# A change to a kernel

A Trainium2 kernel in Tile. Each change is traced through the code before it is run; then its result is given, and at the end why.

## The inputs

From the reference program:

~~~python
D_MODEL = 1024
BATCH = 1
SEQ = 1024
DEPTH = 1
N_ATTN_HEADS = 8
HEAD_DIM = 64
ATTN_WIDTH = N_ATTN_HEADS * HEAD_DIM
CONV_GROUPS = 8
CONV_WIDTH = 512
CONV_K = 3
D_FF = 4 * D_MODEL
PLE_DIM = 256
Q_BLOCK = 128
EPS = 1e-6
SPLIT_SIZES = (ATTN_WIDTH, ATTN_WIDTH, ATTN_WIDTH, CONV_WIDTH, CONV_WIDTH, CONV_WIDTH, D_MODEL, D_MODEL)
SPLIT_POINTS = tuple(int(v) for v in np.cumsum(SPLIT_SIZES)[:-1])
D_IN = sum(SPLIT_SIZES)
DEPTH_2 = 2
N_MEM = 256
BLOCK_Q = 128
MIX_WIDTH = D_MODEL
MEM_WIDTH = D_MODEL // 4
MAIN_WIDTH = MIX_WIDTH - MEM_WIDTH
MEM_HEADS = 4
MEM_DIM = MEM_WIDTH // MEM_HEADS
MLA_V = 64
MLA_HEADS = MAIN_WIDTH // MLA_V
MLA_NOPE = 64
MLA_ROPE = 32
MLA_QK = MLA_NOPE + MLA_ROPE
Q_LORA = 384
KV_LORA = 256
ROPE_THETA = 10000.0
MAX_POS_OFFSET = 4096
FOX_DIM = 64
FOX_HEADS = MAIN_WIDTH // FOX_DIM
N_A = (DEPTH_2 + 1) // 2
N_B = DEPTH_2 // 2
A_IN = Q_LORA + KV_LORA + MLA_ROPE + MEM_WIDTH + MIX_WIDTH
_drawn_inputs = setup_inputs
def setup_inputs(seed=0):
    out = dict(first_inputs(seed))
    for name, value in second_inputs(seed + 1).items():
        if name != "x":
            out[name + "_2"] = value
    return out
def setup_inputs(seed=0):
    import zlib
    import numpy as np
    out = dict(_drawn_inputs(seed))
    spreads = {}
    factors = {'g_ple': 8.0,
     'norm_pre_2': 5.145,
     'norm_post_2': 7.744,
     'mem_norm_2': 8.0,
     'q_norm_a_2': 8.0,
     'kv_norm_a_2': 8.0}
    for name, (base, spread) in spreads.items():
        noise = np.random.default_rng([zlib.crc32(name.encode()), seed]).standard_normal(out[name].shape)
        drawn = base * np.exp(spread * noise) if base else spread * noise
        out[name] = __import__('jax').numpy.asarray(drawn.astype(out[name].dtype))
    for name, factor in factors.items():
        out[name] = (out[name] * factor).astype(out[name].dtype)
    return out
~~~

## The kernel

This version passes the check below. Parts that the changes do not touch are left out, as marked.

~~~python
import math
from contextlib import ExitStack
import concourse.bass as bass
import concourse.tile as tile
from concourse import mybir
from concourse._compat import with_exitstack
F32 = mybir.dt.float32
F32R = mybir.dt.float32r
BF16 = mybir.dt.bfloat16
I32 = mybir.dt.int32
AF = mybir.ActivationFunctionType
ALU = mybir.AluOpType
AX = mybir.AxisListType
PSUM = bass.MemoryType.PSUM
DRAM = bass.MemoryType.DRAM
P = 128
S = 1024
D = 1024
H = 512
NT = S // P
# ... lines 21 to 23 left out
class Net:
    def __init__(self, ctx, tc, a):
        self.tc, self.nc, self.a = tc, tc.nc, a
        nc = self.nc
        self.const = ctx.enter_context(tc.tile_pool(name="const", bufs=1))
        self.w = ctx.enter_context(tc.tile_pool(name="w", bufs=2))
        self.wx, self.wn = None, 0
        self.sm = ctx.enter_context(tc.tile_pool(name="sm", bufs=6))
        self.dram = ctx.enter_context(tc.tile_pool(name="dram", bufs=1, space=DRAM))
# ... lines 33 to 47 left out
    def mask(self, out, keep):
# ... lines 49 to 52 left out
        with self.tc.tile_pool(name="mk", bufs=1) as mk:
# ... lines 54 to 65 left out
    def dense(self, st):
        self.wx = st.enter_context(self.tc.tile_pool(name="wx", bufs=4))
        st.callback(lambda: setattr(self, "wx", None))
    def split_w(self, src, n, name="w"):
        nc = self.nc
        pool, tag = self.w, "w"
        if self.wx is not None:
            self.wn += 1
            if self.wn % 3:
                pool, tag = self.wx, "wx"
        raw = self.w.tile([P, n], F32, name=f"{name}_raw", tag="wraw")
        nc.sync.dma_start(out=raw, in_=src)
        hi = pool.tile([P, n], F32R, name=f"{name}_hi", tag=f"{tag}_hi")
        lo = pool.tile([P, n], F32R, name=f"{name}_lo", tag=f"{tag}_lo")
        nc.scalar.activation(out=hi, in_=raw, func=AF.Copy)
        nc.gpsimd.tensor_tensor(out=lo, in0=raw, in1=hi.bitcast(F32), op=ALU.subtract)
        return hi, lo
    def split(self, hi, lo, src, scale=None):
        nc = self.nc
        if scale is None:
            nc.scalar.activation(out=hi, in_=src, func=AF.Copy)
            nc.vector.tensor_tensor(out=lo, in0=src, in1=hi.bitcast(F32), op=ALU.subtract)
        else:
            nc.scalar.activation(out=hi, in_=src, func=AF.Copy, scale=scale)
            nc.vector.scalar_tensor_tensor(out=lo, in0=src, scalar=scale, in1=hi.bitcast(F32),
# ... lines 91 to 98 left out
    def proj_T(self, out, w, wcol, act, kts, half, a0=0):
        lo_, hi_ = half * H, half * H + H
        self.mm3(out, [((w[0][:, wcol(k)], w[1][:, wcol(k)]),
                        (act[0][:, a0 + k, lo_:hi_], act[1][:, a0 + k, lo_:hi_])) for k in range(kts)])
    def bcast(self, pool, src, n, name, tag=None):
        t = pool.tile([P, n], F32, name=name, tag=tag or name)
        self.nc.sync.dma_start(out=t, in_=src.broadcast_to([P, n]))
# ... lines 106 to 125 left out
    def sumsq(self, src, junk, name="ss"):
        ss = self.sm.tile([P, 1], F32, name=name, bufs=None if name == "ss" else 1)
        self.nc.scalar.activation(out=junk, in_=src, func=AF.Square, accum_out=ss)
        return ss
    def norm(self, x, g, xn):
        r = self.rstd(self.sumsq(x, xn), x.shape[-1])
        self.nc.vector.scalar_tensor_tensor(out=xn, in0=x, scalar=r, in1=g, op0=ALU.mult, op1=ALU.mult)
    def transpose_split(self, xn, pst, t, hi, lo, nk, k0):
        nc = self.nc
        for b in range(0, nk, 4):
            m = min(4, nk - b)
            tp = pst.tile([P, H], F32, name="tp", tag="T")
            for j in range(m):
                nc.tensor.transpose(tp[:, j * P:(j + 1) * P], xn[:, (b + j) * P:(b + j + 1) * P], self.ident)
            v = tp[:, :m * P].rearrange("p (k t) -> p k t", k=m)
            self.split(hi[:, k0 + b:k0 + b + m, t * P:(t + 1) * P], lo[:, k0 + b:k0 + b + m, t * P:(t + 1) * P], v)
    def norm_T(self, x, g, pool, pst, t, hi, lo, bufs=None):
        xn = pool.tile([P, D], F32, name="xn", bufs=bufs)
        self.norm(x, g, xn)
        self.transpose_split(xn, pst, t, hi, lo, 8, 0)
    def attn_item(self, A, it):
        nc = self.nc
        c, off = it["chunk"], it["head"]
        for j in range(4):
# ... lines 150 to 156 stand in the diff
            else:
                s = A["ps_s"].tile([P, S], F32, name="s_ps", tag="S2", bufs=A["sb"][1])
            qs = slice(i * P, (i + 1) * P)
            for k0 in range(0, npad, H):
                k1 = min(npad, k0 + H)
                k1 = max(k1, k0 + 256)
                sl = slice(k0, k1)
                diag = it["kind"] == "stick" and k0 <= i * P < k1
                ops = [(x[:, qs], y[:, sl]) for x, y in it["qk"]]
                for n, (x, y) in enumerate(ops):
                    nc.tensor.matmul(s[:, sl], lhsT=x, rhs=y, start=(n == 0),
                                     stop=(n == len(ops) - 1 and not diag))
                if diag:
                    nc.tensor.matmul(s[:, i * P:(i + 1) * P], lhsT=self.identb, rhs=self.mask_lt,
                                     start=False, stop=True)
            if it["kind"] == "stick":
                keep = A["tmp"].tile([P, S], F32, name="keep")
                rr = A["tmp"].tile([P, S + 1], F32, name="rr")
                nc.scalar.activation(out=keep[:, :nk], in_=s[:, :nk], func=AF.Sigmoid, scale=-1.0)
                nc.scalar.activation(out=p[:, :nk], in_=s[:, :nk], func=AF.Sigmoid)
# ... lines 177 to 198 left out
    def row_sums(self, A, it):
# ... lines 200 to 203 left out
        if A["gain"] != 1.0:
            nc.vector.tensor_scalar(out=rs, in0=rs, scalar1=A["gain"], scalar2=None, op0=ALU.mult)
        row = self.dram.tile([1, H], F32, name="row_sums", bufs=4)
        nc.sync.dma_start(out=row.rearrange("o (j p) -> p (o j)", p=P), in_=rs)
        if b == 0:
            it["rows"][c] = A["pp"].tile([P, H], F32, name="rows", tag=f"rows{c}", bufs=1)
        nc.sync.dma_start(out=it["rows"][c][b * 64:(b + 1) * 64, :], in_=row.broadcast_to([64, H]))
    def attn_out(self, A, it):
# ... lines 212 to 214 left out
        o = A["ps_o"].tile([P, H], F32, name="o_ps", tag="O")
# ... lines 216 to 218 left out
        late = []
        for k in range(nkt):
            j0 = 0 if it["nk"] else max(0, k - 4 * c)
            tp = A["ps_t"].tile([P, H], F32, name="tp_at", tag="T")
# ... lines 223 to 225 left out
            ph = A["pp"].tile([P, H], F32R, name="ph", tag="ph", bufs=3)
            pl = A["pp"].tile([P, H], F32R, name="pl", tag="pl", bufs=3)
            self.split(ph[:, q0:], pl[:, q0:], tp[:, q0:])
            late.append((k, q0, ph, pl))
            if len(late) > 2:
                av(*late.pop(0))
            if k % 2 == 1:
                yield
        for x in late:
            av(*x)
        b = it["head"] % 2
        if b == 0:
            it["opair"][c] = A["pp"].tile([P, H], F32, name="opair", tag=f"opair{c}", bufs=1)
# ... lines 239 to 247 left out
    def qk_evac(self, ps, half, T, what, scale=None, n=H):
# ... lines 249 to 251 left out
        def hi(dst, src):
            nc.scalar.activation(out=dst, in_=src, func=AF.Copy, scale=1.0 if scale is None else scale)
        def lo(dst, src, h):
            if scale is None:
                nc.vector.tensor_tensor(out=dst, in0=src, in1=h.bitcast(F32), op=ALU.subtract)
            else:
                nc.vector.scalar_tensor_tensor(out=dst, in0=src, scalar=scale, in1=h.bitcast(F32),
                                               op0=ALU.mult, op1=ALU.subtract)
        if what == "q":
            hi(T["qa"][a, sl], ps[a, :])
            hi(T["qb"][b, sl], ps[b, :])
            lo(T["qa"][b, sl], ps[a, :], T["qa"][a, sl])
            lo(T["qb"][a, sl], ps[b, :], T["qb"][b, sl])
        else:
            hi(T["ka"][a, sl], ps[a, :])
            hi(T["kb"][b, sl], ps[b, :])
            lo(T["kl"][a, sl], ps[a, :], T["ka"][a, sl])
            lo(T["kl"][b, sl], ps[b, :], T["kb"][b, sl])
            nc.sync.dma_start(out=T["ka"][b, sl].bitcast(F32), in_=T["ka"][a, sl].bitcast(F32))
            nc.sync.dma_start(out=T["kb"][a, sl].bitcast(F32), in_=T["kb"][b, sl].bitcast(F32))
    def v_evac(self, A, ps, T, half, n=H):
        nc = self.nc
        vt = A["qk"].tile([P, H], F32, name="vt", tag="vt", bufs=1)
        nc.scalar.activation(out=vt[:, :n], in_=ps, func=AF.Copy)
        m = n // P
        tp = A["ps_t"].tile([P, H], F32, name="tp_v", tag="T")
        for j in range(m):
            nc.tensor.transpose(tp[:, j * P:(j + 1) * P], vt[:, j * P:(j + 1) * P], self.ident)
        src = tp[:, :n].rearrange("p (k h d) -> p k h d", k=m, h=2)
        dst = T["v"][:, half * 4:half * 4 + m]
        for h in range(2):
            self.split(dst[:, :, h, 0, :], dst[:, :, h, 1, :], src[:, :, h, :])
    def ps_proj(self, A):
        if A["early"]:
# ... lines 286 to 292 stand in the diff
        T["v"] = q.tile([P, 8, 2, 2, 64], F32R, name=f"v_{p}", tag="v")
        return T
    def pair_items(self, T, kind, mask, scale, done, extra=None, nk=None):
        items = []
        opair, rows = {}, {}
        for h in range(2):
            x = "qa" if h == 0 else "qb"
            r = slice(0, 64) if h == 0 else slice(64, 128)
            ops = [(T[x], T["ka" if h == 0 else "kb"]), (T[x][r], T["kl"][r])]
            if extra is not None:
                ops = [extra[h]] + ops
            masked = mask(h) if mask else None
            for c in range(2):
                items.append(dict(head=h, chunk=c, kind=kind, mask=masked, scale=scale, nk=nk, qk=ops,
                                  v=(lambda k, h=h: T["v"][:, k, h, :, :].rearrange("p a d -> p (a d)")),
                                  opair=opair, rows=rows, p={}, done=done))
# ... lines 309 to 323 stand in the diff
        ia = ib = 0
        da = db = False
        while not (da and db):
            if not da and (db or ia * nb <= ib * na):
                if next(a, StopIteration) is StopIteration:
                    da = True
                ia += 1
            elif not db:
                if next(b, StopIteration) is StopIteration:
                    db = True
                ib += 1
    def run_pairs(self, A, producers, items_of, extra=None):
        n = len(producers)
        for _ in producers[0][1]():
            pass
        A["early"] = False
        pend = None
# ... lines 341 to 346 stand in the diff
            def attn(last):
                nonlocal pend
                for it in items:
                    g1 = self.attn_item(A, it)
                    g2 = self.attn_out(A, pend) if pend is not None else iter(())
                    per = 1 if pend is None or pend["chunk"] == 0 or pend["nk"] else 2
                    for _ in g1:
                        yield
                        for _ in range(per):
                            if next(g2, StopIteration) is not StopIteration:
                                yield
                    for _ in g2:
                        yield
                    pend = it
                if last:
                    for _ in self.attn_out(A, pend):
                        yield
            self.merge(attn(p == n - 1), 24 if items[0]["nk"] else 32, chain(dense), max(1, sum(d[0] for d in dense)))
    def start(self):
        nc, tc, a = self.nc, self.tc, self.a
        self.pp = self.dram.tile([S, D], F32, name="pp")
        with ExitStack() as st:
            one = st.enter_context(tc.tile_pool(name="st1", bufs=1))
            xp = st.enter_context(tc.tile_pool(name="xp", bufs=3))
            psm = st.enter_context(tc.tile_pool(name="pss", bufs=4, space=PSUM))
            pst = st.enter_context(tc.tile_pool(name="pst", bufs=2, space=PSUM))
# ... lines 373 to 380 left out
            for k in range(2):
# ... lines 382 to 384 left out
                wp.append(self.split_w(a["w_ple_proj"][k], 1024))
            g = self.bcast(one, a["g_pre_mix"], D, "g0")
            for t in range(NT):
                if t:
                    nc.sync.dma_start(out=xs[t], in_=a["x"][t * P:(t + 1) * P, :])
                self.norm_T(xs[t], g, xp, pst, t, self.act_hi, self.act_lo)
                ts = slice(t * P, (t + 1) * P)
                for n in range(2):
                    sl = slice(n * H, n * H + H)
                    ps = psm.tile([P, H], F32, name="ps_pp")
# ... lines 395 to 398 left out
                    nc.sync.dma_start(out=self.pp[ts, sl], in_=o)
    def conv(self):
        nc, tc, a = self.nc, self.tc, self.a
        hi, lo = self.act_hi, self.act_lo
        act = (hi, lo)
# ... lines 404 to 409 left out
        with ExitStack() as st:
            cv = st.enter_context(tc.tile_pool(name="cv", bufs=1))
            c2 = st.enter_context(tc.tile_pool(name="c2", bufs=2))
            psm = st.enter_context(tc.tile_pool(name="psm", bufs=6, space=PSUM))
            ch = cv.tile([P, 4, S], F32R, name="ch")
            cl = cv.tile([P, 4, S], F32R, name="cl")
            for m in range(4):
# ... lines 417 to 420 left out
                for gi in (16, 20, 12):
                    w = self.split_w(a["w_in"][gi + m], 1024)
                    for h in range(2):
                        ps = psm.tile([P, H], F32, name="ps")
# ... lines 425 to 438 left out
                            self.split(ch[:, m, sl], cl[:, m, sl], y[:, sl])
            for m in range(8):
                w = self.split_w(a["w_in"][32 + m], 1024)
                w2 = self.split_w(a["w_conv_out"][m], 512)
                s = c2.tile([P, S], F32, name="s_yc")
                for h in range(2):
                    sl = slice(h * H, h * H + H)
                    ps = psm.tile([P, H], F32, name="ps")
                    self.proj_T(ps, w, col, act, 8, h)
                    nc.scalar.activation(out=s[:, sl], in_=ps, func=AF.Sigmoid, bias=bg[:, 8 + m:9 + m])
                    ps2 = psm.tile([P, H], F32, name="ps")
                    self.proj_T(ps2, w2, col, (ch, cl), 4, h)
                    nc.vector.tensor_tensor(out=s[:, sl], in0=ps2, in1=s[:, sl], op=ALU.mult)
                nc.sync.dma_start(out=sT[m], in_=s)
    def stick(self):
        nc, tc, a = self.nc, self.tc, self.a
        hi, lo = self.act_hi, self.act_lo
        act = (hi, lo)
        col = lambda k: slice(k * P, (k + 1) * P)
        bg = self.bg
# ... lines 459 to 465 stand in the diff
                    T = Ts[p] = self.pair_tiles(A, p)
                    for gi, what in ((4, "k"), (8, "v"), (0, "q")):
                        w = self.split_w(a["w_in"][gi + p], 1024)
                        for h in range(2):
                            ps = self.ps_proj(A)
                            self.proj_T(ps, w, col, act, 8, h)
                            if what == "v":
                                self.v_evac(A, ps, T, h)
                            else:
                                self.qk_evac(ps, h, T, what, 0.125 if what == "q" else None)
                            yield
                return gen
            def gate(m):
                def gen():
                    w = self.split_w(a["w_in"][24 + m], 1024)
                    for h in range(2):
                        ps = self.ps_proj(A)
                        self.proj_T(ps, w, col, act, 8, h)
                        s = A["pp"].tile([P, H], F32, name="ga", tag="ga", bufs=1)
                        nc.scalar.activation(out=s, in_=ps, func=AF.Sigmoid, bias=bg[:, m:m + 1])
# ... lines 486 to 488 left out
            def items_of(p):
                def done(c, op):
                    oh = A["pp"].tile([P, H], F32R, name="oh", tag="oh", bufs=1)
# ... lines 492 to 495 left out
                return self.pair_items(Ts[p], "stick", None, 1.0, done)
# ... lines 497 to 501 left out
    def mix(self):
        nc, tc, a = self.nc, self.tc, self.a
        hi, lo = self.act_hi, self.act_lo
        act = (hi, lo)
        col = lambda k: slice(k * P, (k + 1) * P)
        sT, gaT, oT = self.sT, self.gaT, self.oT
        with ExitStack() as st:
            cv = st.enter_context(tc.tile_pool(name="mxo", bufs=1))
            c2 = st.enter_context(tc.tile_pool(name="mx2", bufs=2))
            psm = st.enter_context(tc.tile_pool(name="psmx", bufs=6, space=PSUM))
            oh = cv.tile([P, 4, S], F32R, name="oh4")
            ol = cv.tile([P, 4, S], F32R, name="ol4")
            w0 = self.split_w(a["w_attn_out"][0], 512)
# ... lines 515 to 519 left out
            for m in range(8):
                w = self.split_w(a["w_attn_out"][m], 512) if m else w0
# ... lines 522 to 525 left out
                for h in range(2):
                    sl = slice(h * H, h * H + H)
                    ps = psm.tile([P, H], F32, name="ps_y")
# ... lines 529 to 531 left out
                    self.split(hi[:, m, sl], lo[:, m, sl], ga[:, sl])
    def out_stage(self, wsrc, gpost, gpre, xsrc, xdst, filler=None):
        nc, tc = self.nc, self.tc
        hi, lo = self.act_hi, self.act_lo
        with ExitStack() as st:
            xp = st.enter_context(tc.tile_pool(name="xpo", bufs=2))
            one = st.enter_context(tc.tile_pool(name="one", bufs=1))
            psm = st.enter_context(tc.tile_pool(name="pso", bufs=6, space=PSUM))
            pst = st.enter_context(tc.tile_pool(name="psto", bufs=2, space=PSUM))
# ... lines 541 to 543 left out
            late, s0 = [], {}
            def turn(xn, t):
                self.transpose_split(xn, pst, t, hi, lo, 8, 0)
            for n in range(2):
                ws = [self.split_w(wsrc[n, k], 1024) for k in range(4)]
                half = slice(n * H, n * H + H)
                def mm(r, k, ts):
                    wh, wl = (w[:, (k % 2) * H:(k % 2) * H + H] for w in ws[k // 2])
                    a, b = hi[:, k, ts], lo[:, k, ts]
# ... lines 553 to 557 left out
                for t0, t1 in [(0, first)] + [(t, t + 1) for t in range(first, NT)]:
                    for t in range(t0, t1):
                        rs[t] = psm.tile([P, H], F32, name="r_o", tag="r")
# ... lines 561 to 563 left out
                    for t in range(t0, t1):
# ... lines 565 to 583 left out
                        if gn is not None:
                            xn = xp.tile([P, D], F32, name="xn", bufs=4)
                            self.norm(x, gn, xn)
                            late.append((xn, t))
                            if len(late) > 3:
                                turn(*late.pop(0))
            if filler is not None:
                filler(psm)
            for xn, t in late:
                turn(xn, t)
    def mlp(self):
        nc, tc, a = self.nc, self.tc, self.a
        hi, lo = self.act_hi, self.act_lo
        act = (hi, lo)
        col = lambda k: slice(k * P, (k + 1) * P)
        with ExitStack() as st:
            fp = st.enter_context(tc.tile_pool(name="fp", bufs=3))
            f2 = st.enter_context(tc.tile_pool(name="f2", bufs=2))
            fs = {}
            def up_half(j, w, h, psm):
                if h == 0:
                    fs[j] = (fp.tile([P, S], F32R, name="fh"), fp.tile([P, S], F32R, name="fl"))
                ps = psm.tile([P, H], F32, name="ps_f", tag="r")
# ... lines 607 to 612 left out
            def up_w(js):
                return [(j, self.split_w(a["w_up"][j], 1024)) for j in js]
            w01 = []
            def filler(psm):
                w01.extend(up_w([0, 1]))
                for j, w in w01:
                    up_half(j, w, 0, psm)
            self.out_stage(a["w_o"], a["g_post_mix"], a["g_pre_mlp"], a["x"], self.xd, filler)
            self.use_sqrt = False
            ac = st.enter_context(tc.tile_pool(name="acc", bufs=1))
            gl = st.enter_context(tc.tile_pool(name="gl", bufs=2))
            f3 = st.enter_context(tc.tile_pool(name="f3", bufs=2))
            psm = st.enter_context(tc.tile_pool(name="psf", bufs=6, space=PSUM))
            pst = st.enter_context(tc.tile_pool(name="pstf", bufs=2, space=PSUM))
            acc = ac.tile([P, NT, D], F32, name="acc")
            def gain(src):
                g = gl.tile([P, D], F32, name="gain", tag="gain")
                nc.sync.dma_start(out=g, in_=src.broadcast_to([P, D]))
                return g
            def up(js):
                ws = up_w(js)
                for h in range(2):
                    for j, w in ws:
                        up_half(j, w, h, psm)
            gp, gn = gain(a["g_post_mlp"]), gain(a["g_ple"])
# ... lines 638 to 648 left out
            def turn(t):
                self.transpose_split(xn[t], pst, t, hi, lo, 8, 0)
            def down(js, after=None):
                ws = [self.split_w(a["w_down"][j], 1024) for j in js]
                for t in range(NT):
                    ts = slice(t * P, (t + 1) * P)
                    for n in range(2):
                        sl = slice(n * H, n * H + H)
                        ps = psm.tile([P, H], F32, name="ps_d", tag="r")
                        self.mm3(ps, [((fs[j][0][:, ts], fs[j][1][:, ts]), (w[0][:, sl], w[1][:, sl]))
                                      for j, w in zip(js, ws)])
# ... lines 660 to 665 left out
            def ple(n, t, ws):
                ts = slice(t * P, (t + 1) * P)
                sl = slice(n * H, n * H + H)
                ps = psm.tile([P, H], F32, name="ps_pg", tag="r")
                self.mm3(ps, [((hi[:, k, ts], lo[:, k, ts]),
                               tuple(w[:, (k % 2) * H:(k % 2) * H + H] for w in ws[k // 2])) for k in range(8)])
                g = f2.tile([P, H], F32, name="g_p", tag="rl")
                pp = f3.tile([P, H], F32, name="pp_t", bufs=1)
                nc.sync.dma_start(out=pp, in_=self.pp[ts, sl])
                nc.scalar.activation(out=g, in_=ps, func=AF.Sigmoid)
                nc.vector.tensor_tensor(out=g, in0=g, in1=pp, op=ALU.mult)
                nc.gpsimd.tensor_tensor(out=acc[:, t, sl], in0=acc[:, t, sl], in1=g, op=ALU.add)
            for j, w in w01:
                up_half(j, w, 1, psm)
# ... lines 680 to 686 left out
            def after(t):
                final(t)
                if t == 0:
                    wg.extend(self.split_w(a["w_ple_gate"][0, k], 1024) for k in range(4))
                if t > 1:
                    ple(0, t - 2, wg)
                if t > 0:
                    turn(t - 1)
# ... lines 695 to 697 left out
            turn(NT - 1)
            g0 = gain(a["norm_pre_2"][0:1])
            w1 = [self.split_w(a["w_ple_gate"][1, k], 1024) for k in range(4)]
            ple(0, NT - 1, wg)
            for t in range(NT):
# ... lines 703 to 706 left out
                if t > 0:
                    turn(t - 1)
            self.use_sqrt = True
            self.gT = self.dram.tile([8, P, S], F32, name="gT_a")
            self.g01 = [self.split_w(a["w_a_gate"][m], 1024) for m in range(2)]
            for m in range(2):
                ps = psm.tile([P, H], F32, name="ps_g", tag="r")
# ... lines 714 to 717 left out
            turn(NT - 1)
    def mem_norm(self, one, pst):
        nc, a = self.nc, self.a
        g = self.bcast(one, a["mem_norm_2"], D, "g_mem", "qm_qa")
        self.mT = (one.tile([P, 8, 256], F32R, name="mh"), one.tile([P, 8, 256], F32R, name="ml"))
        for t in range(2):
            x = one.tile([P, D], F32, name="m0", tag="qm_qb")
            nc.sync.dma_start(out=x, in_=a["mem_2"][t * P:(t + 1) * P, :])
            xn = one.tile([P, D], F32, name="xn_m", tag="rope_lo")
            self.norm(x, g, xn)
            self.transpose_split(xn, pst, t, *self.mT, 8, 0)
    def mem(self, psm, pst, two):
        nc, a = self.nc, self.a
        self.mkv = self.dram.tile([2, 2, 5, P, 256], F32, name="mkv")
        A = {"qk": two, "ps_t": pst}
        mh, ml = self.mT
        for l in range(2):
            for p in range(2):
                T = {k: two.tile([P, 256], F32R, name=f"m_{k}", tag=k) for k in ("ka", "kb", "kl")}
                T["v"] = two.tile([P, 2, 2, 2, 64], F32R, name="m_v", tag="v")
                for what, gi in (("k", p), ("v", 2 + p)):
                    w = self.split_w(a["w_mem_kv_2"][l, gi], 1024)
                    ps = psm.tile([P, 256], F32, name="ps_mem", tag="ad")
                    self.mm3(ps, [((w[0][:, k * P:(k + 1) * P], w[1][:, k * P:(k + 1) * P]),
                                   (mh[:, k, :], ml[:, k, :])) for k in range(8)])
                    if what == "k":
                        self.qk_evac(ps, 0, T, "k", n=256)
                    else:
                        self.v_evac(A, ps, T, 0, n=256)
                for j, k in enumerate(("ka", "kb", "kl")):
                    nc.sync.dma_start(out=self.mkv[l, p, j], in_=T[k].bitcast(F32))
                nc.sync.dma_start(out=self.mkv[l, p, 3:5].rearrange("k p n -> p k n"),
                                  in_=T["v"].bitcast(F32).rearrange("p k h a d -> p k (h a d)"))
# ... lines 751 to 756 left out
    def gated(self, A, yT, kt, gate):
        nc = self.nc
        def done(c, op):
            sl = slice(c * H, c * H + H)
            nc.gpsimd.tensor_tensor(out=op, in0=op, in1=gate(c), op=ALU.mult)
            yh = A["pp"].tile([P, H], F32R, name="yh", tag="oh", bufs=1)
# ... lines 763 to 775 left out
    def rope_table(self, pool, cs, cos):
        nc = self.nc
        turn = 0.25 if cos else 0.0
        rc = pool.tile([P, 2], F32, name="rope_c")
        nc.sync.dma_start(out=rc, in_=self.a["rope_const"])
        pi = pool.tile([P, S], I32, name="pos_i", tag="qm_qa")
        nc.sync.dma_start(out=pi, in_=self.a["positions_2"].broadcast_to([P, S]))
        k = pool.tile([P, S], F32, name="rope_k", tag="qm_qb")
# ... lines 784 to 786 left out
        nc.vector.tensor_scalar(out=k, in0=cs, scalar1=1.0 / TWO_PI, scalar2=turn, op0=ALU.mult, op1=ALU.add)
# ... lines 788 to 795 left out
        nc.vector.tensor_scalar(out=cs, in0=cs, scalar1=turn * TWO_PI, scalar2=lim, op0=ALU.add, op1=ALU.min)
# ... lines 797 to 800 left out
    def layer_a(self):
        nc, tc, a = self.nc, self.tc, self.a
        hi, lo = self.act_hi, self.act_lo
        act = (hi, lo)
# ... lines 805 to 809 left out
        self.vd_a = self.dram.tile([6, P, NT, 256], F32, name="vd_a")
        with ExitStack() as s2:
            d1 = s2.enter_context(tc.tile_pool(name="ad1", bufs=1))
            d2 = s2.enter_context(tc.tile_pool(name="ad2", bufs=2))
            psm = s2.enter_context(tc.tile_pool(name="psad", bufs=6, space=PSUM))
            pst = s2.enter_context(tc.tile_pool(name="pstad", bufs=2, space=PSUM))
            gq = self.bcast(d1, a["q_norm_a_2"], 384, "g_q")
            gkv = self.bcast(d1, a["kv_norm_a_2"], 256, "g_kv")
            def unit(w, h):
                ps = psm.tile([P, H], F32, name="ps_ad", tag="ad")
                self.proj_T(ps, w, col, act, 8, h)
                return ps
            def gate(m, w, h):
                ps = unit(w, h)
                g = d2.tile([P, H], F32, name="g_ad", tag="kr1")
                nc.scalar.activation(out=g, in_=ps, func=AF.Silu)
                nc.sync.dma_start(out=gT[m, :, h * H:h * H + H], in_=g)
            self.mem_norm(d1, pst)
            for m in range(0, 8, 2):
                ws = [self.split_w(a["w_a_gate"][m + j], 1024) for j in range(2)] if m else self.g01
                for h in range(0 if m else 1, 2):
                    for j in range(2):
                        gate(m + j, ws[j], h)
            cos = d1.tile([P, S], F32, name="cos")
            sin = d1.tile([P, S], F32, name="sin")
            self.rope_table(d1, cos, True)
            self.rope_table(d1, sin, False)
            krt = d1.tile([P, S], F32R, name="krt", tag="rope_hi")
            w = self.split_w(a["w_a_kr"], 1024)
            for h in range(2):
                sl = slice(h * H, h * H + H)
                ps = unit(w, h)
                t1 = d2.tile([32, H], F32, name="kr1")
                t2 = d2.tile([32, H], F32, name="kr2")
# ... lines 844 to 849 left out
            for p in range(2):
                T = {k: d1.tile([P, S], F32R, name=f"qm_{k}", tag=f"qm_{k}") for k in ("qa", "qb")}
                w = self.split_w(a["w_a_qm"][p], 1024)
                for h in range(2):
                    self.qk_evac(unit(w, h), h, T, "q", 0.125)
                nc.sync.dma_start(out=qmd[p, 0], in_=T["qa"].bitcast(F32))
                nc.sync.dma_start(out=qmd[p, 1], in_=T["qb"].bitcast(F32))
            wq = [self.split_w(a["w_a_cq"][k], 768) for k in range(4)]
            wkv = [self.split_w(a["w_a_ckv"][k], 1024) for k in range(2)]
            xq = d1.tile([P, NT, 384], F32, name="xq")
            late = []
            def c_part(t, n, ws, kp):
                ts = slice(t * P, (t + 1) * P)
                ps = psm.tile([P, n], F32, name="ps_c", tag="ad")
                self.mm3(ps, [((hi[:, k, ts], lo[:, k, ts]),
                               tuple(w[:, (k % kp) * n:(k % kp) * n + n] for w in ws[k // kp])) for k in range(8)])
                return ps
            for t in range(NT):
                self.norm(c_part(t, 384, wq, 2), gq, xq[:, t, :])
            for t in range(NT):
                ps = c_part(t, 256, wkv, 4)
                xkv = d2.tile([P, 256], F32, name="xkv", bufs=3)
                self.norm(ps, gkv, xkv)
                self.transpose_split(xq[:, t, :], pst, t, hi, lo, 3, 0)
                late.append((xkv, t))
# ... lines 875 to 883 stand in the diff
                rl = d1.tile([P, S], F32R, name="rope_lo", tag="rope_lo")
                for h in range(2):
                    sl = slice(h * H, h * H + H)
                    ts = []
                    for x, table in enumerate((cos, sin)):
                        ps = psm.tile([P, H], F32, name="ps_r", tag="ad")
                        self.proj_T(ps, w, lambda k: slice(k * 256 + x * P, k * 256 + x * P + P), act, 3, h)
                        ts.append(d2.tile([P, H], F32, name="rope_t", tag=f"kr{x + 1}"))
                        nc.vector.tensor_tensor(out=ts[x], in0=ps, in1=table[:, sl], op=ALU.mult)
                    nc.gpsimd.tensor_tensor(out=ts[0], in0=ts[0], in1=ts[1], op=ALU.add)
# ... lines 894 to 910 stand in the diff
    def load_v(self, vd, T):
        self.nc.sync.dma_start(out=T["v"].bitcast(F32).rearrange("p k h a d -> p k (h a d)"), in_=vd)
    def attn_a(self):
        nc, tc, a = self.nc, self.tc, self.a
        hi, lo = self.act_hi, self.act_lo
        act = (hi, lo)
        col = lambda k: slice(k * P, (k + 1) * P)
        yT = self.yTd = self.dram.tile([8, 2, P, S], F32, name="yT_a")
        gT, qmd = self.gT, self.qmd
        with ExitStack() as st:
            one = st.enter_context(tc.tile_pool(name="a1", bufs=1))
            krt = hi[0:96, 7, :]
# ... lines 923 to 929 stand in the diff
            def produce(i):
                kind, p = kinds[i]
                def gen_mem():
                    T = Ts[i] = self.pair_tiles(A, i)
                    self.load_mkv(0, p, T)
                    nc.sync.dma_start(out=T["qa"].bitcast(F32), in_=qmd[p, 0])
                    nc.sync.dma_start(out=T["qb"].bitcast(F32), in_=qmd[p, 1])
                    yield
# ... lines 938 to 948 stand in the diff
                            self.qk_evac(ps, h, T, what)
                            yield
                return (1, gen_mem) if kind == "mem" else (4, gen)
            def items_of(i):
                kind, p = kinds[i]
                kt = 6 + p if kind == "mem" else p
                gt = [A["pp"].tile([P, H], F32, name="gt", tag=f"gt{c}", bufs=1) for c in range(2)]
                for c in range(2):
                    nc.sync.dma_start(out=gt[c], in_=gT[kt, :, c * H:c * H + H])
                done = self.gated(A, yT, kt, lambda c: gt[c])
                if kind == "mem":
                    return self.pair_items(Ts[i], "soft", None, 1.0, done, nk=256)
                return self.pair_items(Ts[i], "soft", lambda h: lambda i, p: below[:, S - p.shape[-1]:],
                                       96.0 ** -0.5, done, extra=[(q, krt) for q in Ts[i]["qr"]])
            self.run_pairs(A, [produce(i) for i in range(8)], items_of)
        with ExitStack() as st:
            self.dense(st)
            self.load_y(yT)
            self.fox_gates(st)
    def fox_gates(self, st):
# ... lines 969 to 971 left out
        d1 = st.enter_context(tc.tile_pool(name="bd1", bufs=1))
        bf = d1.tile([12, 1], F32, name="bf")
        nc.sync.dma_start(out=bf, in_=a["b_f_2"])
        one_c = d1.tile([12, 1], F32, name="one_c")
        nc.vector.memset(one_c, 1.0)
        mn = d1.tile([12, S], F32, name="mn")
        e = d1.tile([12, S], F32, name="e_f")
        wf = []
        def part(psm, h):
            if not wf:
                wf.append(self.split_w(a["w_b_f"], 1024))
            sl = slice(h * H, h * H + H)
            ps = psm.tile([P, H], F32, name="ps_f", tag="r")
# ... lines 985 to 987 left out
        self.out_stage(a["w_out_2"][0], a["norm_post_2"][0:1], a["norm_pre_2"][1:2], self.xd, self.xd,
                       lambda psm: part(psm, 0))
        with tc.tile_pool(name="psbd", bufs=1, space=PSUM) as psm:
            part(psm, 1)
        nc.scalar.activation(out=e, in_=e, func=AF.Exp, scale=-1.0)
        nc.scalar.activation(out=e, in_=e, func=AF.Ln, bias=one_c)
        nc.vector.tensor_tensor(out=mn, in0=mn, in1=e, op=ALU.subtract)
        F = e
        nc.vector.tensor_tensor_scan(out=F, data0=mn, data1=mn, initial=0.0, op0=ALU.add, op1=ALU.bypass)
        self.f_rows = self.dram.tile([12, S], F32, name="f_rows")
        nc.sync.dma_start(out=self.f_rows, in_=F)
        self.f_col = self.const.tile([P, NT, 12], F32, name="f_col")
        with tc.tile_pool(name="psft", bufs=1, space=PSUM) as psm:
            ps = psm.tile([P, NT, 12], F32, name="ps_ft")
            for t in range(NT):
                nc.tensor.transpose(ps[:, t, :], F[:, t * P:(t + 1) * P], self.ident[0:12, 0:12])
            nc.vector.tensor_copy(out=self.f_col, in_=ps)
    def layer_b(self):
        nc, tc, a = self.nc, self.tc, self.a
        act = (self.act_hi, self.act_lo)
# ... lines 1008 to 1014 stand in the diff
            def produce(i):
                kind, p = kinds[i]
                def gen():
                    T = Ts[i] = self.pair_tiles(A, i)
                    if kind == "mem":
                        self.load_mkv(1, p, T)
                        todo = (("q", a["w_b_qm"][p]),)
                    else:
                        for h in range(2):
                            T["f", h] = A["qk"].tile([P, S], F32, name="f_row", tag=f"f_row{h}", bufs=1)
                            nc.sync.dma_start(out=T["f", h], in_=self.f_rows[2 * p + h:2 * p + h + 1].broadcast_to([P, S]))
                        todo = (("k", a["w_b_qkv"][6 + p]), ("v", a["w_b_qkv"][12 + p]), ("q", a["w_b_qkv"][p]))
                    for what, src in todo:
                        w = self.split_w(src, 1024)
                        for h in range(2):
                            ps = self.ps_proj(A)
                            self.proj_T(ps, w, col, act, 8, h)
                            if what == "v":
                                self.v_evac(A, ps, T, h)
                            else:
                                self.qk_evac(ps, h, T, what, 0.125 if what == "q" else None)
                            yield
                return (2 if kind == "mem" else 6, gen)
            gts = {}
            def gate(i):
                kind, p = kinds[i]
                def gen():
                    w = self.split_w(a["w_b_gate"][6 + p if kind == "mem" else p], 1024)
                    for h in range(2):
                        ps = self.ps_proj(A)
                        self.proj_T(ps, w, col, act, 8, h)
                        g = gts[i, h] = A["pp"].tile([P, H], F32, name="gt", tag=f"gt{h}", bufs=1)
# ... lines 1047 to 1050 left out
            def items_of(i):
                kind, p = kinds[i]
                T = Ts[i]
                done = self.gated(A, yT, 6 + p if kind == "mem" else p, lambda c: gts[i, c])
                if kind == "mem":
# ... lines 1056 to 1072 left out
STAGES = (("start", "conv"), "stick", ("mix", "mlp", "layer_a"), "attn_a", "layer_b")
# ... lines 1074 to 1076 left out
def lay_out(inputs):
# ... lines 1078 to 1086 left out
    i = {k: np.asarray(v) for k, v in inputs.items()}
# ... lines 1088 to 1116 left out
    a["w_mla_q"] = cols(np.ascontiguousarray(wq[..., :64].reshape(384, 768)))
# ... lines 1118 to 1121 left out
    a["w_mla_k"] = cols(np.ascontiguousarray(wkv[:, :, 0].reshape(256, 768)))
# ... lines 1123 to 1133 left out
def kernel(**inputs):
# ... lines 1135 to 1139 left out
    for name, v in lay_out(inputs).items():
# ... lines 1141 to 1148 left out
~~~

## The check

Each version is built for the chip and then run in the instruction-level simulator with its race detector on. The run must end, and the outputs must be finite and agree with the reference within bounds. A version can fail by a data race, a semaphore race, a deadlock, NaN or inf, wrong values, a read of memory that it has not written, or a refusal by the build. The simulator fills memory that was never written with NaN and refuses most reads of bytes that still belong to an earlier tile. Tile gives a tile its slot at its first write; tiles of one tag take their slots in the order in which the code first writes them, while other ready work may be reordered; a deadlock over slots is found when the kernel is built.

## Change 1, to the kernel above

~~~diff
--- before.py
+++ after.py
@@ -150,7 +150,7 @@
             i = 4 * c + j
             nk = it["nk"] or (i + 1) * P
             npad = max(nk, 256)
-            p = A["pp"].tile([P, max(256, (i + 1) * P)], F32, name=f"p{i}", tag=f"P{i}", bufs=1)
+            p = A["pp"].tile([P, max(256, (i + 1) * P)], F32, name=f"p{i}", tag=f"P{i}", bufs=A["p_bufs"][c])
             added = it["mask"](i, p[:, :nk]) if it["mask"] else None
             if npad <= H and A["sb"][0] and j % 2 == 0:
                 s = A["ps_s"].tile([P, H], F32, name="s_ps", tag="S1", bufs=A["sb"][0])
@@ -286,7 +286,7 @@
             A["turn"] = (A["turn"] + 1) % 3
             if A["turn"]:
                 return A["ps_s"].tile([P, S], F32, name="ps_m2", tag="S2", bufs=A["sb"][1])[:, :H]
-        return A["ps_m"].tile([P, H], F32, name="ps_m", tag="m")
+        return A["ps_m"].tile([P, H], F32, name="ps_m", tag=A["tag_m"])
     def pair_tiles(self, A, p, n=S):
         q = A["qk"]
         T = {k: q.tile([P, S], F32R, name=f"{k}_{p}", tag=k) for k in ("qa", "qb", "ka", "kb", "kl")}
@@ -309,15 +309,17 @@
         return items
     def attn_pools(self, st, banks, stick=False):
         tc = self.tc
-        A = {"sb": banks[:2], "early": True, "turn": 0, "gain": 1.0}
+        A = {"sb": banks[:2], "early": True, "turn": 0, "gain": 1.0, "p_bufs": (1, 1)}
         A["qk"] = st.enter_context(tc.tile_pool(name="qk", bufs=2))
         A["pp"] = st.enter_context(tc.tile_pool(name="pp", bufs=2))
         if stick:
             A["tmp"] = st.enter_context(tc.tile_pool(name="tmp", bufs=1))
         A["ps_s"] = st.enter_context(tc.tile_pool(name="ps_s", bufs=1, space=PSUM))
         A["ps_t"] = st.enter_context(tc.tile_pool(name="ps_t", bufs=banks[2], space=PSUM))
-        A["ps_o"] = st.enter_context(tc.tile_pool(name="ps_o", bufs=1, space=PSUM))
-        A["ps_m"] = st.enter_context(tc.tile_pool(name="ps_m", bufs=banks[3], space=PSUM))
+        A["ps_o"] = st.enter_context(tc.tile_pool(name="ps_o", bufs=banks[4], space=PSUM))
+        A["ps_m"], A["tag_m"] = A["ps_t"], "T"
+        if banks[3]:
+            A["ps_m"], A["tag_m"] = st.enter_context(tc.tile_pool(name="ps_m", bufs=banks[3], space=PSUM)), "m"
         return A
     @staticmethod
     def merge(a, na, b, nb):
@@ -341,6 +343,8 @@
         for p in range(n):
             dense = ([producers[p + 1]] if p + 1 < n else []) + (extra[p] if extra else [])
             items = items_of(p)
+            if A["p_bufs"][1] > 1:
+                items = [items[i] for i in ((0, 2, 1, 3), (1, 3, 0, 2))[p % 2]]
             def chain(gs):
                 for _, g in gs:
                     yield from g()
@@ -459,7 +463,7 @@
         gaT = self.gaT = self.dram.tile([8, P, S], F32, name="gaT")
         oT = self.oT = self.dram.tile([4, 2, P, S], F32, name="oT")
         with ExitStack() as st:
-            A = self.attn_pools(st, (1, 1, 2, 2), stick=True)
+            A = self.attn_pools(st, (0, 2, 2, 1, 1), stick=True)
             Ts = {}
             def produce(p):
                 def gen():
@@ -875,9 +879,6 @@
                 if len(late) > 2:
                     xkv, u = late.pop(0)
                     self.transpose_split(xkv, pst, u, hi, lo, 2, 3)
-            self.mem(psm, pst, d2)
-            for xkv, u in late:
-                self.transpose_split(xkv, pst, u, hi, lo, 2, 3)
             for g in range(3):
                 w = self.split_w(a["w_mla_r"][g], 768)
                 rh = d1.tile([P, S], F32R, name="rope_hi", tag="rope_hi")
@@ -894,17 +895,21 @@
                     self.split(rh[:, sl], rl[:, sl], ts[0])
                 for j, x in enumerate((rh, rl, rh)):
                     nc.sync.dma_start(out=qrd[4 * g:4 * g + 4, 32 * j:32 * j + 32, :], in_=x.bitcast(F32))
+            for xkv, u in late:
+                self.transpose_split(xkv, pst, u, hi, lo, 2, 3)
             for n in range(2):
                 w = [self.split_w(a["w_mla_v"][n], 768)]
-                self.values(self.vd_a[3 * n:3 * n + 3], w, 384, 2, range(3, 5), psm, "ad", d2)
-    def values(self, vd, ws, n, kp, kts, psm, tag, pool):
+                self.values(self.vd_a[3 * n:3 * n + 3], w, 384, 2, range(3, 5), psm, "ad", d1,
+                            ("qm_qa", "qm_qb", "rope_hi", "rope_lo"))
+            self.mem(psm, pst, d2)
+    def values(self, vd, ws, n, kp, kts, psm, tag, pool, tags):
         hi, lo = self.act_hi, self.act_lo
         for t in range(NT):
             ts = slice(t * P, (t + 1) * P)
             ps = psm.tile([P, n], F32, name="ps_v", tag=tag)
             self.mm3(ps, [((hi[:, k, ts], lo[:, k, ts]), tuple(w[:, (j % kp) * n:(j % kp) * n + n] for w in ws[j // kp]))
                           for j, k in enumerate(kts)])
-            v = pool.tile([P, n // 64, 2, 64], F32R, name="v_t")
+            v = pool.tile([P, n // 64, 2, 64], F32R, name="v_t", tag=tags[t % len(tags)])
             self.split(v[:, :, 0, :], v[:, :, 1, :], ps.rearrange("p (h d) -> p h d", d=64))
             self.nc.sync.dma_start(out=vd[:, :, t, :].rearrange("q p c -> p q c"),
                                    in_=v.bitcast(F32).rearrange("p (q h) a d -> p q (h a d)", h=2))
@@ -923,7 +928,8 @@
             below = one.tile([P, S], BF16, name="below")
             self.mask(below, ALU.is_ge)
             nc.sync.dma_start(out=krt.bitcast(F32), in_=self.krd)
-            A = self.attn_pools(st, (0, 2, 2, 1))
+            A = self.attn_pools(st, (0, 2, 3, 0, 1))
+            A["p_bufs"] = (1, 2)
             kinds = [("mla", p) for p in range(6)] + [("mem", 0), ("mem", 1)]
             Ts = {}
             slots = [(hi[0:96, 5, :], hi[0:96, 6, :]), (lo[0:96, 5, :], lo[0:96, 6, :])]
@@ -938,11 +944,11 @@
                 def gen():
                     T = Ts[i] = self.pair_tiles(A, i)
                     qr = T["qr"] = slots[p % 2]
+                    ws = [self.split_w(a["w_mla_k"][p], 256), self.split_w(a["w_mla_q"][p], 384)]
                     for x in range(2):
                         nc.sync.dma_start(out=qr[x].bitcast(F32), in_=self.qrd[2 * p + x])
                     self.load_v(self.vd_a[p], T)
-                    for what, src, kts, a0 in (("k", a["w_mla_k"][p], 2, 3), ("q", a["w_mla_q"][p], 3, 0)):
-                        w = self.split_w(src, kts * P)
+                    for what, w, kts, a0 in (("k", ws[0], 2, 3), ("q", ws[1], 3, 0)):
                         for h in range(2):
                             ps = self.ps_proj(A)
                             self.proj_T(ps, w, col, act, kts, h, a0)
@@ -1008,7 +1014,7 @@
         col = lambda k: slice(k * P, (k + 1) * P)
         yT = self.yTd = self.dram.tile([8, 2, P, S], F32, name="yT_b")
         with ExitStack() as st:
-            A = self.attn_pools(st, (1, 1, 2, 2))
+            A = self.attn_pools(st, (1, 1, 3, 1, 1))
             A["gain"] = 0.5
             kinds = [("fox", p) for p in range(6)] + [("mem", 0), ("mem", 1)]
             Ts = {}
~~~

### Trace

1. The diff, in its order.
 - `attn_item`: SBUF tags P0..P7 take `bufs=A["p_bufs"][c]`.
 - `ps_proj`: the projection PSUM tile takes tag `A["tag_m"]`.
 - `attn_pools`: default `p_bufs` (1, 1), `ps_o` depth `banks[4]`, and `ps_m` either its own pool or an alias of `ps_t` tag "T".
 - `run_pairs`: four items are permuted when `p_bufs[1] > 1`.
 - `stick`: banks (0,2,2,1,1).
 - `layer_a`: `mem` moves to the end, the flush of `late` moves behind the rope loop, and `v_t` moves from `d2` to four `d1` tags.
 - `attn_a`: banks (0,2,3,0,1), `p_bufs` (1,2), and both weight splits hoisted.
 - `layer_b`: banks (1,1,3,1,1).

2. PSUM banks. A `[P, S]` F32 tile is 4096 B, two banks; `[P, H]` is one.
 - `stick`: S2 2×2, T 2, O 1, m 1, so 8.
 - `attn_a`: S2 4, T 3, O 1, so 8.
 - `layer_b`: S1 1, S2 2, T 3, O 1, m 1, so 8.
 The Trainium skill gives 8 banks per partition, so all three fit exactly. With `sb[0]` = 0 the test `A["sb"][0] and j % 2 == 0` is false, so S1 is never allocated. All three printed callers pass five numbers.

3. `stick` with one `m` bank. Each `ps` is written by `proj_T` and read by `qk_evac`, `v_evac` or the sigmoid before the `yield`, so the next `m` tile follows its reader in code. Early turns use S2, now two deep, each evacuated in the same step. T stays at 2, and the order of `tp_v` and `tp_at` is unaltered. This closes.

4. Permutation and halves. `pair_items` gives indices h0c0, h0c1, h1c0, h1c1. Even pairs become h0c0, h1c0, h0c1, h1c1; odd pairs h0c1, h1c1, h0c0, h1c0. `rows[c]` and `opair[c]` are created at `b == 0` and completed at `b == 1`. In both orders head 0 comes before head 1 for each chunk, so no `KeyError` and no half-filled tile arises. The `done` closures use `gt[c]` of their own pair.

5. P4..P7 at depth 2. Between pair 0 and pair 1 four chunk-1 items follow each other. Item n+1 takes the slot of item n-1, whose `attn_out` is exhausted by `for _ in g2` during item n. The slot's readers are all earlier in code.

6. P0..P3 keep depth 1, yet h0c0 and h1c0 are now adjacent, and pair 1 to pair 2 gives four such items. Does this deadlock? `attn_item(h1c0)` at j=0 wants P0 while `attn_out(h0c0)`, coded after it, still has to transpose the old P0. The new first write must wait for those transposes.
 - The old readers need the old `p` (written), T slots, `ph`/`pl` and the O bank. None needs the new item's `s` or `p`.
 - `s` tiles for j=0 and j=1 fill both S2 slots and j=2 waits; `attn_out` uses no S2, and after `early` is False neither does `ps_proj`.
 - Other ready work may be reordered, so the transposes are not held behind the blocked write. They finish, P0 is released, and the item continues.
 The cost is lost overlap, with no cycle in printed lines. Lines 177 to 198, 212 to 214, 216 to 218 and 223 to 225 are left out.

7. Could the shared T tag close that cycle? T is first written in code order, mixing `ps_m` of producer p+1 with `tp_at` of the pending item. A `ps_m` leaves T once `qk_evac` writes qa/qb/ka/kb/kl of pair p+1; with `bufs=2` those wait for pair p-1's score matmuls. These belong to items coded before pair p, and the P slots they need depend only on `attn_out` calls of earlier items, whose T tiles come earlier. For the last pair-1 item h1c0, P0 needs `attn_out(h0c0)`, all coded before pair 2 begins. `load_v` writes `v` by DMA, so no T tile waits for a v slot in `attn_a`. `ph`/`pl` have three slots, and `av(*late.pop(0))` runs once three are pending, before the fourth is written. No cycle results.

8. `rows{c}` across pairs: pair 1 starts at h0c1 while h1c1 of pair 0 is pending, so the new `rows1` may wait for that item's reader. That reader is independent of the new rows. The new DMA reads its own DRAM `row`, so it does not starve the old one. `gt[c]` waits similarly on the pending `done`, which needs nothing from the new gate.

9. Hoisted weights. `self.split_w(a["w_mla_k"][p], 256)` and the 384 one occupy both `w_hi`/`w_lo` slots; `wx` is None because `dense` opens only in the later stack. The next producer's k weight takes this producer's k slot after matmuls coded earlier. Widths 2·128 and 3·128 match `kts` 2 and 3. `qr` slots by `p % 2` are rewritten by producer p+2, run during pair p+1, after pair p's score matmuls in code.

10. `layer_a` ordering. The rope loop reads act planes 0..2 (`act, 3, h`); the late flush writes planes 3..4; `values` reads `range(3, 5)` after the flush. Two `xkv` tiles remain pending, within depth 3, and no further `xkv` is allocated. `c_part` has read planes 3..4 for all t before the flush. `mem` reads `mT`, whose tags mh and ml are not recycled, and writes `mkv`, first read in `attn_a`.

11. `v_t` tags. `[P, 6, 2, 64]` F32R is 3072 B, inside the 4096 B slots qm_qa, qm_qb, rope_hi, rope_lo. Their last readers are the DMAs to `qmd` and `qrd` and the `krt` use, all earlier. Tags rotate t % 4; Tile makes the reuse wait for the previous `vd` DMA. All of `v` is written by the two `split` halves before that DMA. Scalar and Vector reading PSUM and writing 4-byte SBUF is legal.

12. SBUF in `attn_a`, per partition, where depth 2 adds 2560+3072+3584+4096 = 13312 B.
 - If `act_hi`/`act_lo` are `[P, 8, S]`: 65536.
 - `w`: 24576. `below`: 2048.
 - `qk`: 2·(5·4096+8192) = 57344.
 - `pp`: P tags 18944+13312 = 32256, rows 4096, ph/pl 12288, opair 4096, gt 4096, oh 2048 and, supposing a low partner, 2048: 60928.
 The sum is 210432. The Trainium skill's usable ≈208 KiB is 212992, leaving about 2560 B for small `const` and `sm` tiles (`f_col` is 384, an F32 identity 512). The allocations at lines 33 to 47 and 763 to 775 are left out, so this is tight but not shown to overflow.

13. Weighing. No race, stale read or wrong index follows from the printed lines. The riskiest new access is the write of P0..P3 at depth 1 under adjacent chunk-0 items, closed by the old readers' independence from the new item in `attn_out`. The remaining risk is a build refusal for space in `attn_a`, followed by an unseen dependency in the left-out attention lines. The forecast is a pass.

Verdict before the run: it passes the check (chance of passing: 75 in 100).

### Result

The version passed the check.

## Why change 1 passed

A near version was refused by the build:

~~~text
ValueError: Not enough space for pool "ad2" with 35 kb per partition, max_allocated=0 in MemoryType.SB. There was 30.03125 kb per partition left
  Pool allocated at kernel.py:813
  line 1146, in kernel: tile_net(tc, args)
~~~

From that version to this one (the hunks that bear on the fault; 8 others are left out):

~~~diff
--- before.py
+++ after.py
@@ -896,7 +900,8 @@
             for n in range(2):
                 w = [self.split_w(a["w_mla_v"][n], 768)]
-                self.values(self.vd_a[3 * n:3 * n + 3], w, 384, 2, range(3, 5), psm, "ad", d2)
+                self.values(self.vd_a[3 * n:3 * n + 3], w, 384, 2, range(3, 5), psm, "ad", d1,
+                            ("qm_qa", "qm_qb", "rope_hi", "rope_lo"))
             self.mem(psm, pst, d2)
-    def values(self, vd, ws, n, kp, kts, psm, tag, pool):
+    def values(self, vd, ws, n, kp, kts, psm, tag, pool, tags):
         hi, lo = self.act_hi, self.act_lo
         for t in range(NT):
@@ -905,5 +910,5 @@
             self.mm3(ps, [((hi[:, k, ts], lo[:, k, ts]), tuple(w[:, (j % kp) * n:(j % kp) * n + n] for w in ws[j // kp]))
                           for j, k in enumerate(kts)])
-            v = pool.tile([P, n // 64, 2, 64], F32R, name="v_t", bufs=4)
+            v = pool.tile([P, n // 64, 2, 64], F32R, name="v_t", tag=tags[t % len(tags)])
             self.split(v[:, :, 0, :], v[:, :, 1, :], ps.rearrange("p (h d) -> p h d", d=64))
             self.nc.sync.dma_start(out=vd[:, :, t, :].rearrange("q p c -> p q c"),
~~~

Space in `layer_a` was the tight place. The rule comes from the message: a pool must fit in what is left per partition, and the near version's `ad2` needed 35 kb against 30.03125 kb.

The printed tiles of `d2` give that number. In KiB:
- `kr1` 4 and `kr2` 4
- `xkv` 3
- `ka`, `kb`, `kl` 6
- `v` 4
- `vt` 2
- `v_t` with `bufs=4`: 4 × 3072 B = 12

The sum is 35.

In the starting kernel `v_t` took the pool's depth of 2, hence 6 KiB and a total of 29, which fits if the same space was left.

The passing version calls `values` with `d1` and `tag=tags[t % len(tags)]`, so `ad2` falls to 23. The four tags already hold `[P, S]` 4-byte tiles of 4096 B. Since a tag's slot is the maximum of its tiles, a 3072 B `v_t` adds nothing to `d1`.

The four-deep rotation survives. The tags' earlier tiles are last read before `values` in code, and `mem`, now after it, uses `d2` tags, so Tile's dependencies order the reuse.

On a chip. No chip run of this version is shown, and a pass in the simulator leaves that open.

The trace in hindsight. Step 11 decided it: 6 × 2 × 64 × 4 = 3072 B "inside the 4096 B slots". The trace drew no space conclusion for `ad2`; step 12 summed only `attn_a`, and step 13 placed the remaining risk there, while the near version was refused in `layer_a`. Step 12 rested on left-out allocations and a supposed low partner, steps 6 and 8 on left-out attention lines, step 9 on the unseen stage runner. The pass settles that `attn_a` fits and that depth 1 for P0..P3 with the shared "T" tag makes no slot cycle in the build.

To carry over. When a staging tile gets more slots, or moves to another pool's tags, add up its pool tag by tag and compare the tile with the largest tile each reused tag already holds, then check that those tags' earlier readers come first in code.
